# A change to a kernel

A Trainium2 kernel in raw Bass. Each change is traced through the code before it is run; then its result is given, and at the end why.

## The inputs

From the reference program:

~~~python
D_MODEL = 1024
BATCH = 1
SEQ = 1024
DEPTH = 2
N_MIXERS = 4
NORM_EPS = 1e-6
ROPE_THETA = 10000.0
LIN_CHUNK = 64
ATTN_BLOCK = 128
HGRN_EXPAND = 128
HGRN_HEADS = D_MODEL // HGRN_EXPAND
HGRN_DK = HGRN_EXPAND
HGRN_DV = D_MODEL // HGRN_HEADS
GLA_HEADS = 4
GLA_KEY_DIM = D_MODEL // 2
GLA_VALUE_DIM = D_MODEL
GLA_DK = GLA_KEY_DIM // GLA_HEADS
GLA_DV = GLA_VALUE_DIM // GLA_HEADS
GLA_GATE_RANK = 16
GLA_GATE_NORMALIZER = 16.0
RET_HEADS = 8
RET_DK = D_MODEL // RET_HEADS
RET_DV = 2 * D_MODEL // RET_HEADS
MLA_HEADS = 8
MLA_Q_LORA = 384
MLA_KV_LORA = 128
MLA_NOPE = 128
MLA_ROPE = 64
MLA_V = 128
MLA_QK = MLA_NOPE + MLA_ROPE
FFN_HIDDEN = -(-8 * D_MODEL // (3 * 256)) * 256
kernel_name = "hybrid_hgrn2_gla_retnet_mla_trunk"
~~~

The reference program's inputs, by name, type and shape:

~~~text
x: float32 [1, 1024, 1024]
positions: int32 [1, 1024]
norm_mix: float32 [2, 1024]
norm_ffn: float32 [2, 1024]
hgrn_w_in: float32 [1, 1024, 4096]
hgrn_g_norm: float32 [1, 128]
hgrn_w_out: float32 [1, 1024, 1024]
hgrn_lb_logits: float32 [3, 1024]
gla_w_in: float32 [1, 1024, 3088]
gla_w_gk_up: float32 [1, 16, 512]
gla_b_gk: float32 [1, 512]
gla_g_norm: float32 [1, 256]
gla_w_out: float32 [1, 1024, 1024]
ret_w_in: float32 [0, 1024, 6144]
ret_w_out: float32 [0, 2048, 1024]
mla_w_in: float32 [0, 1024, 576]
mla_g_q_lora: float32 [0, 384]
mla_g_kv_lora: float32 [0, 128]
mla_w_uq: float32 [0, 384, 1536]
mla_w_ukv: float32 [0, 128, 2048]
mla_g_qnorm: float32 [0, 192]
mla_g_knorm: float32 [0, 192]
mla_w_out: float32 [0, 1024, 1024]
ffn_w_gate_up: float32 [2, 1024, 5632]
ffn_w_down: float32 [2, 2816, 1024]
~~~

## The kernel

This version passes the check below. Parts that the changes do not touch are left out, as marked.

~~~python
from contextlib import ExitStack
import concourse.bass as bass
from concourse import mybir
ALU = mybir.AluOpType
ACT = mybir.ActivationFunctionType
F32 = mybir.dt.float32
F32R = mybir.dt.float32r
U8 = mybir.dt.uint8
P = 128
EPS = 1e-6
class Tile:
    def __init__(self, c, m=0, i=0):
        self.c, self.m, self.i = c, m, i
    def plus(self, k):
        return Tile(self.c + k, self.m, self.i)
    def count(self, k):
        return self.c + k + (self.i * self.m if self.m else 0)
    def slot(self):
        return self.c % 2
    def landed(self):
        return 16 * (self.c // 2 + 1) + (self.i * (8 * self.m) if self.m else 0)
# ... lines 22 to 28 stand in the diff
        self.rs = sem("xn_rs")
        self.dg = sem("xn_dg")
        self.bc = sem("xn_bc")
        self.ready = sem("xn_ready")
class MixerSignals:
    def __init__(self, sem, prefix):
# ... lines 35 to 42 left out
        self.level = sem(prefix + "level")
        self.decayed = sem(prefix + "decayed")
        self.merged = sem(prefix + "merged")
        self.vt = sem(prefix + "vt")
        self.vn = sem(prefix + "vn")
        self.kt_t = sem(prefix + "kt_t")
        self.kt_c = sem(prefix + "kt_c")
        self.u = sem(prefix + "u")
        self.states = sem(prefix + "states")
# ... lines 52 to 60 stand in the diff
        self.gs = sem(prefix + "gs")
        self.gated = sem(prefix + "gated")
        self.r_hi = sem(prefix + "r_hi")
        self.r_lo = sem(prefix + "r_lo")
class MlpSignals:
    def __init__(self, sem, prefix):
# ... lines 67 to 69 left out
        self.r_hi = sem(prefix + "r_hi")
        self.r_lo = sem(prefix + "r_lo")
def trunk(nc, x, norm_mix, norm_ffn, hgrn_w_in, hgrn_g_norm, hgrn_w_out, hgrn_lb_logits,
          gla_w_in, gla_w_gk_up, gla_b_gk, gla_g_norm, gla_w_out, ffn_w_gate_up, ffn_w_down, out):
    T, D = x.shape[1], x.shape[2]
    DT = D // P
    NC = T // P
    HALF = T // 2
    HH = D // P
    GH = 4
# ... lines 80 to 84 left out
    LEVELS = 7
# ... lines 86 to 89 left out
    with ctx:
# ... lines 91 to 93 left out
        at = [base]
        def place(name, shape, dt=F32, offset=None):
            nbytes = 1
            for s in shape[1:]:
                nbytes *= s
            nbytes *= 1 if dt == U8 else 4
            if offset is None:
                offset = at[0]
                at[0] += (nbytes + 31) // 32 * 32
            return nc.alloc_sbuf_tensor_at(name, shape, dt, offset=offset)
        xT = place("xT", [P, DT, T])
        h_hi = place("h_hi", [P, DT, T], F32R)
        h_lo = place("h_lo", [P, DT, T], F32R)
        w_raw = place("w_raw", [P, 2, 8, P])
        w_hi = place("w_hi", [P, 2, 8, P], F32R)
        w_lo = place("w_lo", [P, 2, 8, P], F32R)
# ... lines 110 to 123 stand in the diff
        r_hi = place("r_hi", [P, DT, T], F32R, s_at)
        ident = place("ident", [P, P])
        ones = place("ones", [P, P])
        cols = place("cols", [P, 64])
        mask = place("mask", [P, LEVELS, P // 2], U8)
# ... lines 129 to 134 stand in the diff
        rows = z[0:63, 0, 0:P]
        used = at[0] - base
        assert at[0] <= nc.sbuf_usable_end, (at[0], nc.sbuf_usable_end)
        arena = ctx.enter_context(nc.sbuf_tensor("arena", [P, used + 64], U8))
        MIX, FFN, LOGIT, HG, GG, BG = 0, 16, 32, 56, 57, 59
        pp = ctx.enter_context(nc.psum_tensor("pp", [P, 4, HALF], F32))
        pa = ctx.enter_context(nc.psum_tensor("pa", [P, 2, HALF], F32))
        pb = ctx.enter_context(nc.psum_tensor("pb", [P, 2, HALF], F32))
        def sem(name):
            return ctx.enter_context(nc.semaphore(name))
# ... lines 145 to 147 left out
        const, cols_t, cols_ready, lb_step, lb_exp, nb_ready, mask_step = (sem("const"), sem("cols_t"), sem("cols_ready"),
                                                                 sem("lb_step"), sem("lb_exp"), sem("nb_ready"), sem("mask_step"))
        x_turned, x_stored, x_sq = sem("x_turned"), sem("x_stored"), sem("x_sq")
        xn = NormSignals(sem)
        out_t, out_c, out_done = sem("out_t"), sem("out_c"), [sem("out_done0"), sem("out_done1")]
        mh, mg = MixerSignals(sem, "h_"), MixerSignals(sem, "g_")
        zf, zs, f_part = sem("zf"), sem("zs"), sem("f_part")
        ff = [MlpSignals(sem, f"ff{l}_") for l in range(2)]
        def halves(ap):
            return ap.rearrange("p (k t) -> p k t", k=2)
        def tok(ap):
            return ap.rearrange("p (c t) -> p c t", c=NC)
        def pair(t):
            return pp[:, 2 * t.slot():2 * t.slot() + 2, :]
        def rms2():
            return halves(rms_x[:, :])
# ... lines 164 to 170 stand in the diff
        vnH = vn[:, 0:NC * P].rearrange("p (c v) -> p c v", c=NC)
        vnG = vn[:, :].rearrange("p (c v) -> p c v", c=NC)
        ktc = tok(kt[:, :])
        def wcols(w, k0, n, col, width=P):
# ... lines 175 to 179 left out
        FFN_TILES = 2 * FT + 3 * DT
        N_GK = N_F0 + FFN_TILES
        N_G = N_GK + 1
# ... lines 183 to 251 left out
        def _(pe):
# ... lines 253 to 285 left out
            def level(m, h, j):
                b = 1 << j
                pe.wait_ge(m.decayed, h * STEPS + (1 + 2 * j))
                pe.wait_ge(m.merged, h * 8 + max(1, j))
                qv = qp[:, :].rearrange("p (c k s) -> p c k s", c=NC, s=2 * b)[:, :, :, b:]
                for c in range(NC):
                    mm = pe.matmul(pa[:, j % 2, c * 64:(c + 1) * 64].rearrange("p (k s) -> p k s", s=b),
                                   ks[:, c * P:(c + 1) * P], qv[:, c], start=True, stop=True)
                mm.then_inc(m.level, 1)
            def turn_keys(m, h):
                pe.wait_ge(m.decayed, h * STEPS + STEPS)
                for bank in (1, 0):
                    pe.wait_ge(m.merged, h * 8 + (7 if bank else 8))
                    if bank == 1 and m is mh:
                        pe.wait_ge(m.vn, h * 2 + 1)
                    if bank == 0 and m is mh:
                        pe.wait_ge(m.vn, h * 2 + 2)
                    for c in range(4 * bank, 4 * bank + 4):
                        mm = pe.transpose(pa[:, bank, (c % 4) * P:(c % 4 + 1) * P],
                                          ks[:, c * P:(c + 1) * P], ident[:, :])
                    mm.then_inc(m.kt_t, 1)
            def updates(h):
                pe.wait_ge(mh.kt_c, h * 2 + 2)
                for bank in (1, 0):
                    cs = range(4, 7) if bank else range(0, 4)
                    for c in cs:
                        mm = pe.matmul(pa[:, bank, (c % 4) * P:(c % 4 + 1) * P], ktc[:, c, :], vnH[:, c, :],
                                       start=True, stop=True)
                    mm.then_inc(mh.u, 1)
            def updates_g(h, part):
                pe.wait_ge(mg.kt_c, h * 2 + 2)
                for q in range(2):
                    if part:
                        pe.wait_ge(mg.states, h * 7 + 2 * (q + 1))
                    for c in (4 * part + 2 * q, 4 * part + 2 * q + 1):
                        if c < 7:
                            mm = pe.matmul(pa[:, 1 - q, (c % 2) * 256:(c % 2 + 1) * 256], ktc[:, c, :],
                                           vnG[:, c, :], start=True, stop=True)
                    mm.then_inc(mg.u, 1)
# ... lines 325 to 329 left out
            def inter(m, h, st):
                pe.wait_ge(m.states, h * 7 + 7)
                for c in range(1, NC):
# ... lines 333 to 347 stand in the diff
            pe.transpose(pp[:, 0, 0:63], rows, ident[0:63, 0:63]).then_inc(cols_t, 1)
            for c in range(NC):
                pe.wait_ge(x_in[c], 16)
                ps = pb if c % 2 else pa
                if c >= 2:
                    pe.wait_ge(x_stored, c - 1)
                for d in range(DT):
                    mm = pe.transpose(ps[:, d // 4, (d % 4) * P:(d % 4 + 1) * P], o[:, c, d * P:(d + 1) * P],
                                      ident[:, :])
                mm.then_inc(x_turned, 1)
            pe.wait_ge(cols_ready, 1)
            def h_ready(norm):
# ... lines 360 to 374 stand in the diff
                    pe.wait_ge(mh.merged, h * 8 + (7 if bank else 8))
                    if bank == 1:
                        pe.wait_ge(evac, zi_count(h))
                    for c in range(4 * bank, 4 * bank + 4):
                        mm = pe.transpose(pa[:, bank, (c % 4) * P:(c % 4 + 1) * P], z[:, 0, c * P:(c + 1) * P],
                                          ident[:, :])
                    mm.then_inc(mh.vt, 1)
            def zi_count(h):
                return 3 if isinstance(h, int) and h == 0 else h * 4 + 2
            def h_intra(h, later):
                if later:
                    pe.wait_ge(mh.onorm, h)
                else:
                    pe.wait_ge(xn.ready, 1)
# ... lines 389 to 399 stand in the diff
                    1: [lambda: level(mh, p, 6)], 3: [lambda: turn_values(p)],
                    5: [lambda: turn_keys(mh, p)], 7: [lambda: updates(p)]})
                tile(t.plus(1), h_hi, h_lo, slots={
                    1: [lambda: h_intra(p, later)], 3: [lambda: inter(mh, p, lambda c: stH[:, c, :])],
                    7: [lambda: h_stats(p)]})
                tile(t.plus(2), h_hi, h_lo, slots={
                    3: [lambda: h_spread(p), lambda: diagonal(mh, h)],
                    5: [lambda: level(mh, h, 0)], 7: [lambda: level(mh, h, 1)]})
# ... lines 408 to 416 stand in the diff
            for j in range(2, 6):
                level(mh, 0, j)
            hgrn(Tile(N_H + 3), 1, False)
            with pe.Fori(2, HH) as h:
# ... lines 421 to 443 stand in the diff
                    pe.wait_ge(evac, d_done + (N_END - DT))
                    if not first:
                        pe.wait_ge(out_c, d_done - 1)
                    for c in range(NC):
                        mm = pe.transpose(pa[:, c // 4, (c % 4) * P:(c % 4 + 1) * P],
                                          z[:, par, c * P:(c + 1) * P], ident[:, :])
                    mm.then_inc(out_t, 1)
                return emit
            def split_ready(m, order):
                def ready(k, at_k):
                    pe.wait_ge(m.r_lo, at_k + 1)
# ... lines 455 to 478 stand in the diff
                        pe.wait_ge(xn.ms, 3)
# ... lines 480 to 486 stand in the diff
                    mm.then_inc(zf, 1)
                return emit
            def g_turn_values(h, j):
                for bank in (0, 1):
                    if j == 0:
                        pe.wait_ge(evac, N_G + 1 if isinstance(h, int) and h == 0 else h * 6 + (N_G - 1))
                        if not (isinstance(h, int) and h == 0):
                            pe.wait_ge(mg.states, h * 7)
                            pe.wait_ge(mg.ms, h)
                    else:
                        pe.wait_ge(evac, N_G + 2 if isinstance(h, int) and h == 0 else h * 6 + N_G)
                        pe.wait_ge(mg.vn, h * 4 + bank + 1)
                    for c in range(4 * bank, 4 * bank + 4):
                        mm = pe.transpose(pa[:, bank, (c % 4) * P:(c % 4 + 1) * P], z[:, j, c * P:(c + 1) * P],
                                          ident[:, :])
                    mm.then_inc(mg.vt, 1)
# ... lines 503 to 505 left out
            def g_intra(h, j, later=True):
                if j == 0 and later:
                    pe.wait_ge(mg.onorm, h * 2)
                elif j == 0:
                    pe.wait_ge(zs, 5 * GH)
                if j == 1:
                    pe.wait_ge(mg.o_out, h * 2 + 1)
# ... lines 513 to 525 stand in the diff
                        {1: [lambda: level(mg, h, 3)], 3: [lambda: level(mg, h, 4)],
                         5: [lambda: level(mg, h, 5)], 7: [lambda: level(mg, h, 6)]})
            def gla(t, h, later):
# ... lines 529 to 548 stand in the diff
            for part in (a, b):
                for k in (1, 3, 5, 7):
                    for emit in part[k]:
                        emit()
            gla(Tile(N_G + 4), 1, False)
            with pe.Fori(2, GH) as h:
                gla(Tile(N_G - 2, 6, h), h, True)
# ... lines 556 to 568 stand in the diff
        def _(act):
            def split(t):
                act.wait_ge(landed[t.slot()], t.landed())
                if not (t.m == 0 and t.c < 2):
                    act.wait_ge(tile_done, t.count(-1))
                act.activation(w_hi[:, t.slot(), :, :], w_raw[:, t.slot(), :, :], ACT.Copy).then_inc(hi_ready, 1)
            def step(t):
                split(t.plus(2))
# ... lines 577 to 600 left out
            def keys_copy(m, h, first):
                if not first:
                    act.wait_ge(m.bc, h)
                for q, bank in enumerate((1, 0)):
                    act.wait_ge(m.kt_t, h * 2 + q + 1)
                    act.activation(kt[:, bank * HALF:(bank + 1) * HALF], pa[:, bank, :], ACT.Copy).then_inc(m.kt_c, 1)
            def values_copy(h, first):
                if not first:
                    act.wait_ge(mh.o_done, h)
                for q, bank in enumerate((1, 0)):
# ... lines 611 to 621 stand in the diff
            def sigmoid(t, slot, done):
                act.wait_ge(evac, t.count(1))
                act.activation(sg[:, :], z[:, slot, :], ACT.Sigmoid).then_inc(done, 1)
            def hgrn(t, h, first, gate=True):
# ... lines 626 to 630 left out
                if not first:
                    act.wait_ge(mh.q_ready, h)
# ... lines 633 to 639 stand in the diff
                step(t.plus(2))
                if not first:
# ... lines 642 to 648 left out
            last = HH - 1
            values_copy(last, False)
            keys_copy(mh, last, False)
# ... lines 652 to 658 stand in the diff
                        act.wait_ge(*w)
                    act.activation(r_hi[:, k, :], o[:, k, :], ACT.Copy).then_inc(m.r_hi, 1)
            def to_x(n0, norm=None, final=False, skip_last=False):
                def one(t, d):
                    step_t = not (final and t.m == 0 and t.c + 2 >= N_END)
                    if step_t:
                        step(t)
                    if norm is not None:
# ... lines 667 to 677 stand in the diff
                        if not (isinstance(d, int) and d < 2):
                            act.wait_ge(out_done[par], (d - par) * 8)
                        stage = (sg if par == 0 else aux)[:, :]
                        act.activation(halves(stage), pa[:, :, :], ACT.Copy).then_inc(out_c, 1)
                        act.wait_ge(out_c, d + 1)
                        dst = out[0].rearrange("(c p) d -> p c d", p=P)[:, :, bass.ds(d * P, P)]
# ... lines 684 to 700 left out
            def mlp(l, n0, norm):
                for f0, k, n, nd, end in ffn_starts(n0):
                    def pair_(t, i, f0=f0):
# ... lines 704 to 708 left out
                        dst = r_hi[:, i, :] if isinstance(i, int) else r_hi[:, bass.ds(i, 1), :].rearrange("p a t -> p (a t)")
# ... lines 710 to 714 left out
                    with act.Fori(lead, k) as i:
                        pair_(Tile(n, 2, i), i)
# ... lines 717 to 723 stand in the diff
                f = o[:, 4 + h, :]
                act.activation(halves(sg[:, :]), ps, ACT.Abs, bias=cols[:, BG + h:BG + h + 1]).then_inc(zs, 1)
                act.wait_ge(zs, 5 * h + 1)
                act.activation(sg[:, :], sg[:, :], ACT.Exp, scale=-1.0).then_inc(zs, 1)
                act.wait_ge(zs, 5 * h + 2)
                act.activation(sg[:, :], sg[:, :], ACT.Ln, bias=1.0).then_inc(zs, 1)
# ... lines 730 to 733 left out
                act.wait_ge(zs, 5 * h + 5)
                act.activation(sg[:, :], sg[:, :], ACT.Exp, scale=-1.0 / 16).then_inc(mg.sig_f, 1)
            store_rms(2)
            act.wait_ge(nb_ready, 1)
            step(Tile(N_GK))
            step(Tile(N_G))
# ... lines 740 to 747 stand in the diff
                for bank in (0, 1):
# ... lines 749 to 760 stand in the diff
                sigmoid(t, j, mg.sig_g)
            def gla(t, h):
# ... lines 763 to 779 left out
            with act.Fori(2, GH) as h:
                gla(Tile(N_G - 2, 6, h), h)
            keys_copy(mg, GH - 1, False)
            step(Tile(N_GO - 2))
# ... lines 784 to 791 stand in the diff
            split_out(mg, [3, 6, 7], {3: [(mg.bc, GH)], 6: [(mg.gated, 2 * GH)], 7: [(mg.gated, 2 * GH + 1)]})
            to_x(N_GO, norm=3)
            mlp(1, N_F1, 3)
            for par in range(2):
                act.wait_ge(out_done[par], 16 * DT // 2)
        @block.vector
# ... lines 798 to 804 stand in the diff
            dve.wait_ge(lb_step, 1)
            dve.tensor_tensor(lbt[:, 4, :], lbt[:, 3, :], lg[:, 2], ALU.max).then_inc(lb_step, 1)
            dve.wait_ge(lb_step, 2)
            dve.tensor_tensor(lbt[:, 0:3, :], lg, lbt[:, 4:5, :].to_broadcast([P, 3, HH]),
                              ALU.subtract).then_inc(lb_step, 1)
# ... lines 810 to 816 left out
            dve.tensor_tensor(lbt[:, 4, :], lbt[:, 0, :], lbt[:, 3, :], ALU.mult).then_inc(lb_step, 1)
            dve.wait_ge(lb_step, 7)
            dve.tensor_scalar(lbt[:, 5, :], lbt[:, 4, :], -1.0, 1.0, ALU.mult, ALU.add).then_inc(lb_step, 1)
            dve.tensor_scalar(nbg[:, :], cols[:, BG:BG + GH], -1.0, None, ALU.mult).then_inc(nb_ready, 1)
            for c in range(NC):
                dve.wait_ge(x_turned, c + 1)
# ... lines 823 to 835 stand in the diff
                                         dyn(h_hi, d).bitcast(F32), ALU.mult, ALU.subtract).then_inc(xn.lo, 1)
# ... lines 837 to 842 stand in the diff
                dve.tensor_tensor(halves(dst), pair(t), rms2(), ALU.mult).then_inc(evac, 1)
            def gate_of(m, h):
                return fg[:, 0:T] if m is mh else dyn(o, h + 4)
            def decay0(m, h):
                dve.wait_ge(m.diag, h + 1)
                dve.tensor_tensor(qp[:, :], qp[:, :], gate_of(m, h), ALU.mult).then_inc(m.decayed, 1)
# ... lines 849 to 866 left out
            def merge(m, h, j):
                b = 1 << j
                dst = sc[:, :, :].rearrange("p c (k s) -> p c k s", s=2 * b)[:, :, :, b:]
                src = pa[:, j % 2, :].rearrange("p (c k s) -> p c k s", c=NC, s=b)
# ... lines 871 to 875 left out
            def states(m, h, st, width):
# ... lines 877 to 879 left out
                for c in range(7):
# ... lines 881 to 886 left out
                    src = pa[:, bank, (c % per) * width:(c % per + 1) * width]
# ... lines 888 to 893 left out
            def mean_sq(m, h, count, dv):
                dve.wait_ge(m.stats, count)
                dve.tensor_scalar(ms[:, :], pa[:, 1, 0:NC], 1.0 / dv, EPS, ALU.mult, ALU.add).then_inc(m.ms, 1)
# ... lines 897 to 900 left out
            def hgrn(t, h, first):
# ... lines 902 to 918 left out
                if not first:
                    mean_sq(mh, p, h, P)
                dve.wait_ge(mh.sig_q, h + 1)
# ... lines 922 to 928 stand in the diff
                merge_diag(mh, h, first)
                level_done(mh, h, 0)
# ... lines 931 to 940 left out
            last = HH - 1
# ... lines 942 to 945 left out
            def split_out(m, order, first):
                for at_k, k in enumerate(order):
                    dve.wait_ge(m.r_hi, first + at_k + 1)
                    dve.tensor_tensor(r_lo[:, k, :], o[:, k, :], r_hi[:, k, :].bitcast(F32),
                                      ALU.subtract).then_inc(m.r_lo, 1)
# ... lines 951 to 964 stand in the diff
                    dve.wait_ge(tile_done, t.count(1))
                    xs = dyn(xT, d)
                    if final:
                        par = t.slot() ^ (n0 % 2)
                        if not (isinstance(d, int) and d < 2):
                            dve.wait_ge(out_t, d - 1)
                        dve.tensor_tensor(halves(z[:, par, :]), halves(xs), pair(t), ALU.add).then_inc(evac, 1)
                    else:
                        dve.tensor_tensor(halves(xs), halves(xs), pair(t), ALU.add).then_inc(evac, 1)
# ... lines 974 to 979 stand in the diff
                    one(Tile(n0, 2, i), i * 2)
                    one(Tile(n0 + 1, 2, i), i * 2 + 1)
# ... lines 982 to 1019 left out
            queries(Tile(N_G + 2), 0)
            keys(Tile(N_G + 3))
# ... lines 1022 to 1035 stand in the diff
                keys(t.plus(3))
                g_levels(t, h, False)
                dve.wait_ge(mg.vt, h * 4 + 4)
# ... lines 1039 to 1042 left out
                level_done(mg, h, 6)
            with dve.Fori(1, GH) as h:
                gla(Tile(N_G - 2, 6, h), h)
# ... lines 1046 to 1056 stand in the diff
            mlp(1, N_F1, 3)
        @block.gpsimd
        def _(pool):
            def dyn(ten, k):
                return ten[:, k, :] if isinstance(k, int) else ten[:, bass.ds(k, 1), :].rearrange("p a t -> p (a t)")
            pool.memset(ones[:, :], 1.0).then_inc(const, 1)
            pool.wait_ge(const, 1)
# ... lines 1064 to 1069 stand in the diff
                src = ones[:, 0:64].rearrange("p (k s) -> p k s", s=b)
                pool.affine_select(m0, src, [[-2 * b, 64 // b], [0, b]], ALU.is_ge, 0.0, base=0,
# ... lines 1072 to 1083 left out
            def step(t):
                split(t.plus(2))
# ... lines 1086 to 1092 left out
            def block_gates(m, h):
                for j in range(7):
                    if j:
                        pool.wait_ge(m.blocks, h * 7 + j)
                    src = (fg[:, 0:T] if m is mh else dyn(o, h + 4)) if j == 0 else fg[:, goff(j):goff(j) + (T >> j)]
                    src = src.rearrange("p (k two) -> p k two", two=2)
                    pool.tensor_tensor(fg[:, goff(j + 1):goff(j + 1) + (T >> (j + 1))].unsqueeze(2),
                                       src[:, :, 0:1], src[:, :, 1:2], ALU.mult).then_inc(m.blocks, 1)
# ... lines 1101 to 1123 left out
            def to_x(n0, final=False):
                pairs = DT // 2 - (1 if final else 0)
                with pool.Fori(0, pairs) as i:
                    step(Tile(n0, 2, i))
                    step(Tile(n0 + 1, 2, i))
# ... lines 1129 to 1146 left out
            def gla_forget(h):
                pool.wait_ge(mg.sig_f, h + 1)
                pool.tensor_tensor(o[:, 4 + h, :], o[:, 4 + h, :], sg[:, :], ALU.mult).then_inc(f_part, 1)
            step(Tile(N_GK))
# ... lines 1151 to 1163 stand in the diff
                power(mg.ms, h, mg.rs)
                step(t.plus(2))
# ... lines 1166 to 1199 left out
~~~

## The check

Each version is built for the chip and then run in the instruction-level simulator with its race detector on. The run must end, and the outputs must be finite and agree with the reference within bounds. A version can fail by a data race, a semaphore race, a deadlock, NaN or inf, wrong values, a read of memory that it has not written, or a refusal by the build. The simulator fills memory that was never written with NaN and refuses most reads of bytes that still belong to an earlier tile. The race detector takes semaphore waits and drains, with what follows from them, as order. Queue order serves between TensorE's matmuls and transposes, except in the row-tile case below; on another engine it does not order a compute instruction's write after an earlier compute instruction's read, whatever the distance. It also counts as data races, when nothing orders them, two engines on one PSUM bank and 32-partition quadrant, reads included; two matmuls from different row tiles of one tiling mode into one bank and quadrant; and two Pool instructions in which different Q7 cores both read or both write the same 16 partitions, the cores being counted from each operand's start partition. A wait on an engine's compute instruction covers its earlier compute instructions. Most reads of SBUF or PSUM bytes last written under another tensor's name are refused, padding included.

## Change 1, to the kernel above

~~~diff
--- before.py
+++ after.py
@@ -22,7 +22,9 @@
 class NormSignals:
     def __init__(self, sem):
         self.sq = sem("xn_sq")
+        self.sum = sem("xn_sum")
         self.stats = sem("xn_stats")
+        self.parts = sem("xn_parts")
         self.hi = sem("xn_hi")
         self.lo = sem("xn_lo")
         self.ms = sem("xn_ms")
@@ -52,9 +54,11 @@
         self.o_done = sem(prefix + "o_done")
         self.o_sq = sem(prefix + "o_sq")
         self.o_out = sem(prefix + "o_out")
+        self.sq_sum = sem(prefix + "sq_sum")
         self.stats = sem(prefix + "stats")
         self.ms = sem(prefix + "ms")
         self.rs = sem(prefix + "rs")
+        self.parts = sem(prefix + "parts")
         self.dg = sem(prefix + "dg")
         self.bc = sem(prefix + "bc")
         self.onorm = sem(prefix + "onorm")
@@ -110,14 +114,18 @@
         rms_x = place("rms_x", [P, T])
         z = place("z", [P, 2, T])
         sg = place("sg", [P, T])
+        aux_at = at[0]
         aux = place("aux", [P, T])
+        dg_lo = place("dg_lo", [P, T], F32R, aux_at)
         o_at = at[0]
         o = place("o", [P, DT, T])
         s_at = at[0]
         qp = place("qp", [P, T])
         ks = place("ks", [P, T])
         sc = place("sc", [P, NC, P])
+        kt_at = at[0]
         kt = place("kt", [P, T])
+        dg_hi = place("dg_hi", [P, T], F32R, kt_at)
         fg = place("fg", [P, 2 * T])
         vn = place("vn", [P, 2 * T])
         r_lo = place("r_lo", [P, DT, T], F32R, o_at)
@@ -129,6 +137,9 @@
         mhalf = place("mhalf", [P, NC])
         ms = place("ms", [P, NC])
         rs = place("rs", [P, NC])
+        rs_hi = place("rs_hi", [P, NC], F32R)
+        rs_lo = place("rs_lo", [P, NC])
+        ones_r = place("ones_r", [P, P], F32R)
         ssq = place("ssq", [P, NC])
         lbt = place("lbt", [P, 6, HH])
         nbg = place("nbg", [P, GH])
@@ -164,7 +175,6 @@
         def goff(j):
             return 2 * T - ((2 * T) >> j)
         sq = kt[:, :]
-        dg = kt[:, :]
         g128 = fg[:, goff(7):goff(7) + NC]
         stH = fg[:, 0:7 * P].rearrange("p (c v) -> p c v", c=7)
         stG = fg[:, 0:7 * 2 * P].rearrange("p (c v) -> p c v", c=7)
@@ -333,15 +343,16 @@
                     mm = pe.matmul(pb[:, c // 4, (c % 4) * P:(c % 4 + 1) * P], st(c - 1), qp[:, c * P:(c + 1) * P],
                                    start=False, stop=True, skip_group_check=True)
                 mm.then_inc(m.o_done, 1)
-            def stats_of(ps, src, start, done):
+            def stats_of(ps, src, done):
                 for c in range(NC):
                     mm = pe.matmul(ps[:, c:c + 1], src[:, c * P:(c + 1) * P], ones[:, 0:1],
-                                   start=(start and c == 0), stop=True, skip_group_check=True)
+                                   start=True, stop=True)
                 mm.then_inc(done, 1)
-            def spread(src, done):
+            def spread(done):
                 for half in range(2):
-                    mm = pe.matmul(pb[:, half, :], ones[:, :], src[:, half * HALF:(half + 1) * HALF],
-                                   start=True, stop=True)
+                    for src in (dg_hi, dg_lo):
+                        mm = pe.matmul(pb[:, half, :], ones_r[:, :], src[:, half * HALF:(half + 1) * HALF],
+                                       start=(src is dg_hi), stop=(src is dg_lo))
                 mm.then_inc(done, 1)
             pe.wait_ge(const, 2)
             pe.wait_ge(rows_in, 96)
@@ -360,15 +371,15 @@
                 def ready(k, at_k):
                     pe.wait_ge(xn.lo, DT * norm + k + 1)
                 return ready
-            def x_stats(d_count, start):
+            def x_stats(norm):
                 def emit():
-                    pe.wait_ge(xn.sq, d_count)
-                    stats_of(pa[:, 1, :], aux[:, :], start, xn.stats)
+                    pe.wait_ge(xn.sum, 7 * norm)
+                    stats_of(pa[:, 1, :], aux[:, :], xn.stats)
                 return emit
             def x_spread(norm):
                 def emit():
-                    pe.wait_ge(xn.dg, norm + 1)
-                    spread(aux[:, :], xn.bc)
+                    pe.wait_ge(xn.dg, 2 * norm + 2)
+                    spread(xn.bc)
                 return emit
             def turn_values(h):
                 for bank in (1, 0):
@@ -389,11 +400,11 @@
                 intra(mh, h, lambda c: vnH[:, c, :])
             def h_stats(h):
                 pe.wait_ge(mh.o_sq, h + 1)
-                stats_of(pa[:, 1, :], sq, True, mh.stats)
+                stats_of(pa[:, 1, :], sq, mh.stats)
             def h_spread(h):
-                pe.wait_ge(mh.dg, h + 1)
+                pe.wait_ge(mh.dg, h * 2 + 2)
                 pe.wait_ge(mh.o_out, h + 1)
-                spread(dg, mh.bc)
+                spread(mh.bc)
             def hgrn(t, h, later):
                 p = h - 1
                 tile(t, h_hi, h_lo, slots={
@@ -408,9 +419,8 @@
                 tile(t.plus(3), h_hi, h_lo, slots={
                     1: [lambda: level(mh, h, 2)], 3: [lambda: level(mh, h, 3)],
                     5: [lambda: level(mh, h, 4)], 7: [lambda: level(mh, h, 5)]})
-            x_spread(0)()
             hgrn_first = Tile(N_H)
-            tile(hgrn_first, h_hi, h_lo, ready=h_ready(0))
+            tile(hgrn_first, h_hi, h_lo, ready=h_ready(0), slots={7: [x_spread(0)]})
             tile(hgrn_first.plus(1), h_hi, h_lo)
             tile(hgrn_first.plus(2), h_hi, h_lo, slots={3: [lambda: diagonal(mh, 0)],
                                                         5: [lambda: level(mh, 0, 0)], 7: [lambda: level(mh, 0, 1)]})
@@ -421,23 +431,17 @@
                 hgrn(Tile(N_H - 1, 4, h), h, True)
             last = HH - 1
             tile(Tile(N_HO - 1), h_hi, h_lo, slots={
-                1: [lambda: level(mh, last, 6)], 3: [lambda: turn_values(last)],
-                5: [lambda: turn_keys(mh, last)], 7: [lambda: updates(last)]})
-            h_intra(last, True)
+                0: [lambda: level(mh, last, 6)], 2: [lambda: turn_values(last)],
+                3: [lambda: turn_keys(mh, last)], 4: [lambda: updates(last)], 6: [lambda: h_intra(last, True)]})
             inter(mh, last, lambda c: stH[:, c, :])
-            def to_x(n0, n, ready, order=None, first_slots=None, norm=None, final=False):
-                def slot(d_done, start, par):
-                    if norm is not None:
-                        return {3: [x_stats(d_done, start)]}
-                    if final:
-                        return {3: [turn_out(d_done, par)]}
-                    return {}
-                base_d = DT * (norm - 1) if norm is not None else 0
+            def to_x(n0, n, ready, order=None, first_slots=None, final=False):
+                def slot(d_done, par):
+                    return {3: [turn_out(d_done, par)]} if final else {}
                 tile(Tile(n0), r_hi, r_lo, n, slots=first_slots, ready=ready, order=order)
-                tile(Tile(n0 + 1), r_hi, r_lo, n, slots=slot(base_d + 1, True, 0))
+                tile(Tile(n0 + 1), r_hi, r_lo, n, slots=slot(1, 0))
                 with pe.Fori(1, DT // 2) as i:
-                    tile(Tile(n0, 2, i), r_hi, r_lo, n, slots=slot(i * 2 + base_d, False, 1))
-                    tile(Tile(n0 + 1, 2, i), r_hi, r_lo, n, slots=slot(i * 2 + (base_d + 1), False, 0))
+                    tile(Tile(n0, 2, i), r_hi, r_lo, n, slots=slot(i * 2, 1))
+                    tile(Tile(n0 + 1, 2, i), r_hi, r_lo, n, slots=slot(i * 2 + 1, 0))
             def turn_out(d_done, par):
                 def emit():
                     first = isinstance(d_done, int) and d_done == 1
@@ -455,24 +459,24 @@
                 return ready
             order_h = [0, 1, 2, 4, 5, 6, 3, 7]
             to_x(N_HO, 8, split_ready(mh, order_h), order_h,
-                 {1: [lambda: h_stats(last)], 5: [lambda: h_spread(last)]}, norm=1)
+                 {1: [lambda: h_stats(last)], 5: [lambda: h_spread(last)]})
             def mlp(l, n0, norm):
                 for f0, k, n, nd, end in ffn_starts(n0):
                     lead = 1 if f0 == 0 else 0
                     if lead:
                         tile(Tile(n), h_hi, h_lo, ready=h_ready(norm),
-                             slots={1: [x_stats(DT * norm, False)], 5: [x_spread(norm)]})
+                             slots={2: [x_stats(norm)], 7: [x_spread(norm)]})
                         tile(Tile(n + 1), h_hi, h_lo)
                     with pe.Fori(lead, k) as i:
                         tile(Tile(n, 2, i), h_hi, h_lo)
                         tile(Tile(n + 1, 2, i), h_hi, h_lo)
                     def hid_ready(kk, at_k, f0=f0):
                         pe.wait_ge(ff[l].r_lo, f0 + kk + 1)
-                    to_x(nd, k, hid_ready, norm=norm + 1 if end and l == 0 else None, final=end and l == 1)
+                    to_x(nd, k, hid_ready, final=end and l == 1)
             mlp(0, N_F0, 1)
             def z_gate(h):
                 def emit():
-                    ps = pb if h % 2 else pa
+                    ps = pb if h else pa
                     if h == 0:
                         pe.wait_ge(up_in, 16)
                         pe.wait_ge(evac, N_GK + 1)
@@ -480,7 +484,7 @@
                     if h == 1:
                         pe.wait_ge(xn.ready, 3)
                     if h >= 2:
-                        pe.wait_ge(zs, 5 * (h - 1))
+                        pe.wait_ge(zs, 5 * h)
                     for half in range(2):
                         mm = pe.matmul(ps[:, half, :], o[0:RANK, 0, h * P:(h + 1) * P],
                                        aux[0:RANK, half * HALF:(half + 1) * HALF], start=True, stop=True)
@@ -513,13 +517,13 @@
                 intra(mg, h, lambda c: vnG[:, c, j * P:(j + 1) * P])
             def g_inter(h, j):
                 inter(mg, h, lambda c: stG[:, c, j * P:(j + 1) * P])
-            def g_stats(h, j):
-                pe.wait_ge(mg.o_sq, h * 2 + j + 1)
-                stats_of(pa[:, 1, :], sq, j == 0, mg.stats)
+            def g_stats(h):
+                pe.wait_ge(mg.sq_sum, h + 1)
+                stats_of(pa[:, 1, :], sq, mg.stats)
             def g_spread(h):
-                pe.wait_ge(mg.dg, h + 1)
+                pe.wait_ge(mg.dg, h * 2 + 2)
                 pe.wait_ge(mg.o_out, h * 2 + 2)
-                spread(dg, mg.bc)
+                spread(mg.bc)
             def g_levels(h):
                 return ({1: [lambda: g_diag(h)], 3: [lambda: level(mg, h, 0)],
                          5: [lambda: level(mg, h, 1)], 7: [lambda: level(mg, h, 2)]},
@@ -529,20 +533,20 @@
                 p = h - 1
                 tile(t, h_hi, h_lo, slots={1: [lambda: turn_keys(mg, p)], 3: [lambda: updates_g(p, 0)],
                                            5: [lambda: updates_g(p, 1)], 7: [lambda: g_intra(p, 0, later)]})
-                tile(t.plus(1), h_hi, h_lo, slots={1: [lambda: g_inter(p, 0)], 5: [lambda: g_stats(p, 0)],
-                                                   7: [lambda: g_intra(p, 1), lambda: g_inter(p, 1)]})
-                tile(t.plus(2), h_hi, h_lo, slots={3: [lambda: g_stats(p, 1)], 7: [lambda: g_turn_values(h, 0)]})
+                tile(t.plus(1), h_hi, h_lo, slots={1: [lambda: g_inter(p, 0)],
+                                                   5: [lambda: g_intra(p, 1), lambda: g_inter(p, 1)]})
+                tile(t.plus(2), h_hi, h_lo, slots={1: [lambda: g_stats(p)], 7: [lambda: g_turn_values(h, 0)]})
                 tile(t.plus(3), h_hi, h_lo, slots={1: [lambda: g_spread(p)], 3: [lambda: g_turn_values(h, 1)]})
                 a, b = g_levels(h)
                 tile(t.plus(4), h_hi, h_lo, slots=a)
                 tile(t.plus(5), h_hi, h_lo, slots=b)
-            tile(Tile(N_GK), h_hi, h_lo, ready=h_ready(2), slots={1: [x_stats(DT * 2, False)], 5: [x_spread(2)]})
+            tile(Tile(N_GK), h_hi, h_lo, ready=h_ready(2), slots={2: [x_stats(2)], 7: [x_spread(2)]})
             tile(Tile(N_G), h_hi, h_lo, slots={3: [z_gate(0)], 7: [z_gate(1)]})
             tile(Tile(N_G + 1), h_hi, h_lo, slots={7: [z_gate(2)]})
             tile(Tile(N_G + 2), h_hi, h_lo, slots={7: [z_gate(3)]})
             def first_values(j):
                 if j == 0:
-                    pe.wait_ge(zs, 15)
+                    pe.wait_ge(zs, 5)
                 g_turn_values(0, j)
             tile(Tile(N_G + 3), h_hi, h_lo, slots={5: [lambda: first_values(0)], 7: [lambda: first_values(1)]})
             a, b = g_levels(0)
@@ -556,13 +560,12 @@
             lastg = GH - 1
             tile(Tile(N_GO - 2), h_hi, h_lo, slots={
                 1: [lambda: turn_keys(mg, lastg)], 3: [lambda: updates_g(lastg, 0)],
-                5: [lambda: updates_g(lastg, 1)], 7: [lambda: g_intra(lastg, 0)]})
+                4: [lambda: updates_g(lastg, 1)], 6: [lambda: g_intra(lastg, 0)], 7: [lambda: g_inter(lastg, 0)]})
             tile(Tile(N_GO - 1), h_hi, h_lo, slots={
-                1: [lambda: g_inter(lastg, 0)], 5: [lambda: g_stats(lastg, 0)],
-                7: [lambda: g_intra(lastg, 1), lambda: g_inter(lastg, 1)]})
+                2: [lambda: g_intra(lastg, 1), lambda: g_inter(lastg, 1)], 6: [lambda: g_stats(lastg)]})
             order_g = [0, 1, 2, 4, 5, 3, 6, 7]
             to_x(N_GO, 8, split_ready(mg, order_g), order_g,
-                 {1: [lambda: g_stats(lastg, 1)], 4: [lambda: g_spread(lastg)]}, norm=3)
+                 {1: [lambda: g_spread(lastg)]})
             mlp(1, N_F1, 3)
             turn_out(DT, 1)()
         @block.scalar
@@ -611,11 +614,9 @@
                     act.wait_ge(mh.vt, h * 2 + q + 1)
                     act.activation(vnH[:, 4 * bank:4 * bank + 4, :],
                                    pa[:, bank, :].rearrange("p (c v) -> p c v", c=4), ACT.Copy).then_inc(mh.vn, 1)
-            def out_copy(m, n_done, o_tile, col, sq_wait=None):
+            def out_copy(m, n_done, o_tile, col, sq_to):
                 act.wait_ge(m.o_done, n_done)
-                if sq_wait:
-                    act.wait_ge(*sq_wait)
-                act.activation(halves(sq), pb[:, :, :], ACT.Square).then_inc(m.o_sq, 1)
+                act.activation(halves(sq_to), pb[:, :, :], ACT.Square).then_inc(m.o_sq, 1)
                 act.activation(halves(o_tile), pb[:, :, :], ACT.Copy, scale=col).then_inc(m.o_out, 1)
             def o_tile(k):
                 return o[:, bass.ds(k, 1), :].rearrange("p a t -> p (a t)") if not isinstance(k, int) else o[:, k, :]
@@ -633,7 +634,7 @@
                     act.wait_ge(mh.gated, h)
                 sigmoid(t, 0, mh.sig_f)
                 if not first:
-                    out_copy(mh, h, o_tile(p), cols[:, HG:HG + 1])
+                    out_copy(mh, h, o_tile(p), cols[:, HG:HG + 1], sq)
                 step(t.plus(1))
                 act.wait_ge(mh.f_ready, h + 1)
                 sigmoid(t.plus(1), 1, mh.sig_q)
@@ -652,7 +653,7 @@
             step(Tile(N_HO - 1))
             act.wait_ge(mh.gated, HH)
             sigmoid(Tile(N_HO - 1), 1, mh.sig_g)
-            out_copy(mh, HH, o[:, last, :], cols[:, HG:HG + 1])
+            out_copy(mh, HH, o[:, last, :], cols[:, HG:HG + 1], sq)
             def split_out(m, order, waits):
                 for k in order:
                     for w in waits.get(k, ()):
@@ -667,11 +668,12 @@
                         gains = MIX + DT if norm == 2 else FFN + DT * (norm // 2)
                         xs = xT[:, d, :] if isinstance(d, int) else xT[:, bass.ds(d, 1), :].rearrange("p a t -> p (a t)")
                         hi = h_hi[:, d, :] if isinstance(d, int) else h_hi[:, bass.ds(d, 1), :].rearrange("p a t -> p (a t)")
-                        if not (isinstance(d, int) and d == 0):
-                            act.wait_ge(xn.stats, d + DT * (norm - 1))
+                        if not (isinstance(d, int) and d < 2):
+                            act.wait_ge(xn.sum, d + (7 * (norm - 1) - 1))
                         act.wait_ge(evac, t.count(1))
                         act.activation(hi, xs, ACT.Copy, scale=cols[:, bass.ds(d + gains, 1)]).then_inc(xn.hi, 1)
-                        act.activation(aux[:, :], xs, ACT.Square).then_inc(xn.sq, 1)
+                        sq_to = aux if isinstance(d, int) and d == 0 else sg
+                        act.activation(sq_to[:, :], xs, ACT.Square).then_inc(xn.sq, 1)
                     if final:
                         par = t.slot() ^ (n0 % 2)
                         act.wait_ge(out_t, d + 1)
@@ -717,7 +719,7 @@
                     to_x(nd, norm=norm + 1 if end and l == 0 else None, final=end and l == 1)
             mlp(0, N_F0, 1)
             def gate_parts(h):
-                ps = (pb if h % 2 else pa)[:, :, :]
+                ps = (pb if h else pa)[:, :, :]
                 act.wait_ge(zf, h + 1)
                 if h:
                     act.wait_ge(f_part, h)
@@ -740,8 +742,9 @@
             gate_parts(0)
             step(Tile(N_G + 1))
             gate_parts(1)
+            step(Tile(N_G + 2))
             gate_parts(2)
-            step(Tile(N_G + 2))
+            step(Tile(N_G + 3))
             gate_parts(3)
             act.wait_ge(f_part, GH)
             def g_values_copy(h, j):
@@ -749,12 +752,11 @@
                     act.wait_ge(mg.vt, h * 4 + 2 * j + bank + 1)
                     act.activation(vnG[:, 4 * bank:4 * bank + 4, j * P:(j + 1) * P],
                                    pa[:, bank, :].rearrange("p (c v) -> p c v", c=4), ACT.Copy).then_inc(mg.vn, 1)
-            step(Tile(N_G + 3))
             g_values_copy(0, 0)
             g_values_copy(0, 1)
             def g_out(h, j):
                 out_copy(mg, h * 2 + j + 1, o_tile(h * 2 + j), cols[:, GG + j:GG + j + 1],
-                         (mg.stats, h * 2 + 1) if j else None)
+                         aux[:, :] if j else sq)
             def g_gate(t, p, j):
                 if j:
                     act.wait_ge(mg.gated, p * 2 + 2)
@@ -784,8 +786,8 @@
             act.wait_ge(mg.gated, 2 * GH - 1)
             sigmoid(Tile(N_GO - 2), 0, mg.sig_g)
             g_out(GH - 1, 0)
+            g_out(GH - 1, 1)
             step(Tile(N_GO - 1))
-            g_out(GH - 1, 1)
             split_out(mg, [0, 1, 2, 4, 5], {0: [(mg.gated, 2 * GH - 1)]})
             act.wait_ge(mg.gated, 2 * GH)
             sigmoid(Tile(N_GO - 1), 1, mg.sig_g)
@@ -798,7 +800,7 @@
         def _(dve):
             def dyn(ten, k):
                 return ten[:, k, :] if isinstance(k, int) else ten[:, bass.ds(k, 1), :].rearrange("p a t -> p (a t)")
-            dve.wait_ge(const, 3 + LEVELS)
+            dve.wait_ge(const, 4 + LEVELS)
             dve.wait_ge(cols_ready, 1)
             lg = cols[:, LOGIT:LOGIT + 3 * HH].rearrange("p (l h) -> p l h", l=3)
             dve.tensor_tensor(lbt[:, 3, :], lg[:, 0], lg[:, 1], ALU.max).then_inc(lb_step, 1)
@@ -823,13 +825,16 @@
                 ps = pb if c % 2 else pa
                 dve.tensor_copy(xT[:, :, c * P:(c + 1) * P],
                                 ps[:, :, :].rearrange("p k (d t) -> p (k d) t", d=4)).then_inc(x_stored, 1)
-            def diag_of(m_rs, count, dst, done):
-                dve.wait_ge(m_rs, count)
-                dve.tensor_tensor(tok(dst), ident[:, :].unsqueeze(1).to_broadcast([P, NC, P]),
-                                  rs[:, :].unsqueeze(2).to_broadcast([P, NC, P]), ALU.mult).then_inc(done, 1)
-            dve.wait_ge(x_sq, NC)
-            dve.tensor_scalar(ms[:, :], ssq[:, :], 1.0 / D, EPS, ALU.mult, ALU.add).then_inc(xn.ms, 1)
-            diag_of(xn.rs, 1, aux[:, :], xn.dg)
+            def diag_of(m, n):
+                dve.wait_ge(m.rs, n + 1)
+                dve.tensor_copy(rs_hi[:, :], rs[:, :]).then_inc(m.parts, 1)
+                dve.wait_ge(m.parts, n * 2 + 1)
+                dve.tensor_tensor(rs_lo[:, :], rs[:, :], rs_hi[:, :].bitcast(F32), ALU.subtract).then_inc(m.parts, 1)
+                for part, dst in ((rs_hi[:, :].bitcast(F32), dg_hi), (rs_lo[:, :], dg_lo)):
+                    if dst is dg_lo:
+                        dve.wait_ge(m.parts, n * 2 + 2)
+                    dve.tensor_tensor(tok(dst[:, :]), ident[:, :].unsqueeze(1).to_broadcast([P, NC, P]),
+                                      part.unsqueeze(2).to_broadcast([P, NC, P]), ALU.mult).then_inc(m.dg, 1)
             def h_lo_of(d, gains, count):
                 dve.wait_ge(xn.hi, count)
                 dve.scalar_tensor_tensor(dyn(h_lo, d), dyn(xT, d), cols[:, bass.ds(d + gains, 1)],
@@ -837,6 +842,9 @@
             dve.wait_ge(x_stored, NC)
             for d in range(DT):
                 h_lo_of(d, MIX, d + 1)
+            dve.wait_ge(x_sq, NC)
+            dve.tensor_scalar(ms[:, :], ssq[:, :], 1.0 / D, EPS, ALU.mult, ALU.add).then_inc(xn.ms, 1)
+            diag_of(xn, 0)
             dve.wait_ge(xn.ready, 1)
             def scaled(t, dst):
                 dve.wait_ge(tile_done, t.count(1))
@@ -922,7 +930,7 @@
                 dve.scalar_tensor_tensor(qp[:, :], z[:, 1, :], SCALE, sg[:, :], ALU.mult,
                                          ALU.mult).then_inc(mh.q_ready, 1)
                 if not first:
-                    diag_of(mh.rs, h, dg, mh.dg)
+                    diag_of(mh, p)
                     o_norm(mh, p, (p,))
                 dve.wait_ge(mh.q_ready, h + 1)
                 decay0(mh, h)
@@ -951,14 +959,14 @@
             split_out(mh, [0, 1, 2], 0)
             mean_sq(mh, last, HH, P)
             split_out(mh, [4, 5], 3)
-            diag_of(mh.rs, HH, dg, mh.dg)
+            diag_of(mh, HH - 1)
             split_out(mh, [6], 5)
             o_norm(mh, last, (last,))
             split_out(mh, [3, 7], 6)
             def x_factor(norm):
-                dve.wait_ge(xn.stats, DT * norm)
+                dve.wait_ge(xn.stats, norm)
                 dve.tensor_scalar(ms[:, :], pa[:, 1, 0:NC], 1.0 / D, EPS, ALU.mult, ALU.add).then_inc(xn.ms, 1)
-                diag_of(xn.rs, norm + 1, aux[:, :], xn.dg)
+                diag_of(xn, norm)
                 dve.wait_ge(xn.ready, norm + 1)
             def to_x(n0, norm=None, final=False):
                 def one(t, d):
@@ -974,6 +982,9 @@
                     if norm is not None:
                         gains = MIX + DT if norm == 2 else FFN + DT * (norm // 2)
                         h_lo_of(d, gains, d + (DT * norm + 1))
+                        if not (isinstance(d, int) and d == 0):
+                            dve.wait_ge(xn.sq, d + (DT * (norm - 1) + 1))
+                            dve.tensor_tensor(aux[:, :], aux[:, :], sg[:, :], ALU.add).then_inc(xn.sum, 1)
                 one(Tile(n0), 0)
                 one(Tile(n0 + 1), 1)
                 with dve.Fori(1, DT // 2) as i:
@@ -1022,14 +1033,18 @@
             g_levels(Tile(N_G), 0, True)
             for j in range(2, 7):
                 level_done(mg, 0, j)
+            def squares(h):
+                dve.wait_ge(mg.o_sq, h * 2 + 2)
+                dve.tensor_tensor(sq, sq, aux[:, :], ALU.add).then_inc(mg.sq_sum, 1)
             def gla(t, h):
                 p = h - 1
                 states(mg, p, stG, 2 * P)
                 dve.wait_ge(mg.gated, h * 2 - 1)
                 scaled(t, z[:, 0, :])
                 scaled(t.plus(1), z[:, 1, :])
-                mean_sq(mg, p, h * 2, 2 * P)
-                diag_of(mg.rs, h, dg, mg.dg)
+                squares(p)
+                mean_sq(mg, p, h, 2 * P)
+                diag_of(mg, p)
                 dve.wait_ge(mg.o_done, h * 2)
                 queries(t.plus(2), h)
                 o_norm(mg, p, (h * 2 - 2, h * 2 - 1))
@@ -1046,11 +1061,12 @@
             states(mg, GH - 1, stG, 2 * P)
             dve.wait_ge(mg.gated, 2 * GH - 1)
             scaled(Tile(N_GO - 2), z[:, 0, :])
+            squares(GH - 1)
             scaled(Tile(N_GO - 1), z[:, 1, :])
             split_out(mg, [0, 1, 2], 0)
-            mean_sq(mg, GH - 1, 2 * GH, 2 * P)
+            mean_sq(mg, GH - 1, GH, 2 * P)
             split_out(mg, [4, 5], 3)
-            diag_of(mg.rs, GH, dg, mg.dg)
+            diag_of(mg, GH - 1)
             o_norm(mg, GH - 1, (2 * GH - 2, 2 * GH - 1))
             split_out(mg, [3, 6, 7], 5)
             to_x(N_GO, norm=3)
@@ -1064,6 +1080,7 @@
             pool.affine_select(ident[:, :], ones[:, :], [[-1, P]], ALU.is_equal, 0.0, base=0,
                                channel_multiplier=1).then_inc(const, 1)
             pool.memset(mhalf[:, :], -0.5).then_inc(const, 1)
+            pool.tensor_copy(ones_r[:, :], ones[:, :]).then_inc(const, 1)
             for j in range(LEVELS):
                 b = 1 << j
                 m0 = qp[:, 64 * j:64 * j + 64].rearrange("p (k s) -> p k s", s=b)
@@ -1151,13 +1168,13 @@
             step(Tile(N_G))
             gla_forget(0)
             step(Tile(N_G + 1))
+            pool.wait_ge(f_part, 1)
+            block_gates(mg, 0)
             gla_forget(1)
+            step(Tile(N_G + 2))
             gla_forget(2)
-            step(Tile(N_G + 2))
+            step(Tile(N_G + 3))
             gla_forget(3)
-            step(Tile(N_G + 3))
-            pool.wait_ge(f_part, GH)
-            block_gates(mg, 0)
             def gla(t, h):
                 step(t)
                 step(t.plus(1))
~~~

### Trace

1. The diff in order.
- New semaphores: `xn.sum`, `xn.parts`, `sq_sum`, `m.parts`.
- `dg_lo` aliases `aux`; `dg_hi` aliases `kt` (both F32R). New `rs_hi`, `rs_lo`, `ones_r`; alias `dg` removed.
- `stats_of` uses start=True per column; `spread` makes two F32R passes into each `pb` bank.
- `x_stats` runs once per norm, after `xn.sum >= 7*norm`; spreads wait for two `dg` increments.
- `x_spread(0)` moves to slot 7; the last HGRN tile gets slots 0,2,3,4,6; `to_x` loses its statistics slots.
- `z_gate` uses `pa` for h=0, otherwise `pb`; its zs wait becomes `5*h`; `first_values` waits 5.
- GLA has one `g_stats` per head; slots move, the last head's too.
- ACT: the norm squares go to `aux` for d=0 and otherwise to `sg`, the GLA squares to `sq` and `aux`; steps move around the gate parts; `g_out(GH-1,1)` comes earlier.
- DVE: `diag_of` is rewritten, h_lo precedes it, `xn.sum` accumulation and `squares` are added.
- Pool: `ones_r` copy, const count 4+LEVELS, `block_gates(mg,0)` earlier.

2. Space. Eight-tile buffers xT, h_hi, h_lo, o and the qp..vn region take 5*32768 = 163840 bytes; weights 24576; rms_x, z, sg, aux 20480. Sum 208896. Small ones: ident 512, ones 512, cols 256, mask 448, mhalf/ms/rs/ssq 128, lbt 192, nbg 32 = 2080. New: 512+32+32 = 576. Total 211552, or 211616 with the arena's 64, against about 208 KiB usable. It fits by about 1,200; the base itself is left out.

3. Norm accumulation. Norm 1: d=0 squares into `aux`, d=1 into `sg`, neither waiting on sum. DVE at d=1 waits `xn.sq >= 2`, adds, sum=1. ACT at d=2 waits `2+(0-1)=1`, so `sg` is free. DVE d=2 waits sq 3. Is DVE's read of its own previous `aux` write ordered? ACT's square of d=2 follows sum 1, and DVE waits for that square: a full chain. At d=7 ACT waits 6 and DVE makes sum 7. Norm 3, d=7: ACT waits 20, DVE makes 21, and PE waits 21. No count is off.

4. Who held `aux` and `sg` before? ACT's d=0 square follows `evac` of the first to_x tile. On PE the last `h_spread` or `g_spread` (slot 5 or 1 of that tile) precedes later matmuls of that tile, so reads of `dg_lo` are over. After x_stats, DVE overwrites `aux` as `dg_lo` only after `xn.stats` and `xn.rs`. The later low-rank write into `aux` follows `xn.ready`, after PE's spread. `sg` is next written behind store_rms or evac, both after DVE's last addition.

5. `diag_of`. n=0: waits rs 1, copies to `rs_hi`, waits parts 1, subtracts, writes `dg_hi`, waits parts 2, writes `dg_lo`; dg=2, which `x_spread(0)` waits for. n=2 gives parts 5 and 6, dg 6. Does the next rewrite of `rs_hi` race DVE's earlier read? Next statistics on PE follow the spread that waited for dg, and the rs wait follows those statistics, so it is ordered. The F32R values are written by DVE as F32R, and `ones_r` by Pool. PE sees `ones_r` through DVE's const wait. Both parts times identity keep the value.

6. `dg_hi` lies in `kt`, which is also `r_hi[:,3,:]`. For norms 1 and 3, PE's x_stats comes after every r_hi matmul of that to_x, and DVE waits for stats. MLP chunk 3 is written long after the spread. For the last GLA head, ACT's `3: [(mg.bc, GH)]` keeps chunk 3 behind the spread, and a complete ACT write under `r_hi` precedes the read. `keys_copy` similarly waits `m.bc`, or for the first head a later PE transpose.

7. `stats_of` start=True on columns 0..7. The Trainium skill's PSUM page says first_mm clears bits over the bank, not data. Each column has one group only, so all eight values survive. The F32R spread opens one group per bank and closes it before the next bank: correct.

8. Does slot 7 hold back `tile_done`? `z_gate(2)` in slot 7 of N_G+1 now waits zs 10, made by gate_parts(1), behind ACT `step(N_G+1)`. That step splits tile N_G+3 and waits `tile_done >= N_G+2`, so tile N_G+1 must be done. If slot 7 came before the last matmul, this would be a cycle. The tile body is left out, but the passing version put `first_values(1)` in slot 7 of N_G+3, needing `mg.vn` from a copy behind ACT `step(N_G+3)`, which waits for that same tile's tile_done. It could run only if tile_done does not depend on slot 7. So gate_parts(1) proceeds here.

9. Remaining gate counts. z_gate(3) waits zs 15, from gate_parts(2), which needs f_part 2. Pool reaches gla_forget(1) after step(N_G+1) and block_gates, before step(N_G+2). ACT step(N_G+2) needs tile N_G+2, after z_gate(2) has been served. ACT step(N_G+3) needs tile N_G+3, after z_gate(3). Pool's step(N_G+3) follows that split. block_gates reads `o[:,4]` behind f_part 1. first_values writes `pa`, whose only gate reader is h=0: zs 5 suffices. `pb` is freed by zs 10 and 15, and by xn.ready 3 at first.

10. GLA head. g_out(p,0) fills `sq`, g_out(p,1) fills `aux`; DVE waits o_sq 2p+2, adds, sq_sum p+1; PE waits it, stats p+1, and mean_sq waits h=p+1. DVE's read of `aux` precedes its dg_lo write through PE stats. For p=0: 2, 1, 1. Last: 8, 4, 4. PE g_stats in slot 6 of N_GO-1 follows g_inter(·,1) in slot 2; ACT's second g_out no longer sits behind step(N_GO-1). DVE squares come before scaled(N_GO-1) and need only slot 2. g_turn_values waits mg.ms h, one per head. No cycle.

11. Startup. x_spread(0) now follows the first tile's h_ready waits; DVE writes h_lo before the diagonal. That works if ACT's h_hi precedes its store_rms(0); those lines are left out and nothing printed contradicts it. The x_stored wait frees `pb`. Last HGRN tile: level 6, values, keys, updates, intra keep their relative order; intra waits onorm 7, made from an earlier tile.

12. Weighing: every printed count and alias closes. The riskiest new access is z_gate(2)'s write of `pb`, closed by `pe.wait_ge(zs, 5 * h)` together with slot 7 not gating tile_done. Second is `dg_lo` over `aux`, closed by the stats/rs chain. Left-out uses of `aux` and ACT's startup order keep some doubt. The forecast is a pass.

Verdict before the run: it passes the check (chance of passing: 77 in 100).

### Result

The version passed the check.

## Why change 1 passed

A near version deadlocked:

~~~text
DeadlockException: Deadlock detected!
simulate(): machine quiescent with 63 timeline(s) still parked — deadlock:
  core 0 I-455: parked on SemWait { wait: SyncWait { sync_type: semaphore, id: 103, ant_name: Some("lo_ready"), wait_mode: sem_ge_reg, wait_value: None, wait_reg: Some("SP_tmp_452") }, receive_overhead_ns: 0 }
  core 0 I-4768: parked on SemWait { wait: SyncWait { sync_type: semaphore, id: 194, ant_name: Some("g_sq_sum"), wait_mode: sem_ge_imm, wait_value: Some(4), wait_reg: None }, receive_overhead_ns: 29 }
[cut]
~~~

From that version to this one:

~~~diff
--- before.py
+++ after.py
@@ -787,6 +787,6 @@
             sigmoid(Tile(N_GO - 2), 0, mg.sig_g)
             g_out(GH - 1, 0)
+            g_out(GH - 1, 1)
             step(Tile(N_GO - 1))
-            g_out(GH - 1, 1)
             split_out(mg, [0, 1, 2, 4, 5], {0: [(mg.gated, 2 * GH - 1)]})
             act.wait_ge(mg.gated, 2 * GH)
~~~

The weakest place is the last GLA head. In tile `N_GO - 1` PE has `g_inter(lastg, 1)` in slot 2 and `g_stats(lastg)` in slot 6, and `g_stats` waits `mg.sq_sum` for 4. DVE reaches 4 in `squares(GH - 1)`, which waits `mg.o_sq` for 8. The eighth increment comes from `g_out(GH-1, 1)` on ACT, which itself needs only slot 2.

In the near version ACT ran `step(Tile(N_GO - 1))` first. It calls `split` on tile `N_GO + 1`, which waits `tile_done` for `N_GO`, so tile `N_GO - 1` must be finished. PE could not finish it: it was stuck in slot 6. The message shows I-4768 parked on `g_sq_sum` with wait value 4, the last-head count. SP's wait on `lo_ready` is likely downstream, and ACT's own wait is not in the uncut part. The left-out tile body must put slot 6 before the matmul that signals `tile_done`, which the deadlock agrees with.

Here `g_out(GH - 1, 1)` stands before the step, so `o_sq` reaches 8, `sq_sum` reaches 4, and the tile ends. The rule comes from the code: an engine issues in order, and a wait for a tile's end must not stand before work that the tile itself awaits ahead of its `tile_done`.

The trace in hindsight. The forecast was right. Step 10 decided it: it recounted 8, 4, 4 for the last head and noted that "ACT's second g_out no longer sits behind step(N_GO-1)", the very order that the near version lacked. It closed this in a clause and did not spell out the cycle through `tile_done`; step 12 ranked `z_gate(2)` as the main risk instead. Steps 2, 8 and 11 rested on left-out lines: the base address, the tile body, and ACT's startup order. Step 8 inferred that slot 7 does not gate `tile_done` from the earlier passing order. The pass settles these doubts for the build and simulator; a chip run is not run.

To carry over. When a statistics wait moves into a slot of the tile that also feeds it, follow the chain through every engine and check that none of them waits for that tile's `tile_done` before supplying its part.
